# A change to a kernel

A Trainium2 kernel in raw Bass. Each change is traced through the code before it is run; then its result is given, and at the end why.

## The inputs

From the reference program:

~~~python
D_MODEL = 1024
BATCH = 1
SEQ = 512
DEPTH = 1
HEAD_DIM = 64
GROUP_WIDTH = D_MODEL // 4
MIX_WIDTH = 4 * GROUP_WIDTH
N_GROUP_HEADS = GROUP_WIDTH // HEAD_DIM
SHORT_CONV_K = 3
DSWA_CONFIGS = ((128, 1), (512, 4), (2048, 16))
POOL_WINDOWS = (2, 4, 8, 16)
POOL_GROUP = GROUP_WIDTH // len(POOL_WINDOWS)
ROPE_THETA = 500000.0
ROPE_DIM = HEAD_DIM // 4
Q_BLOCK = 128
MEM_LEN = 256
XA_HEADS = 4
XA_HEAD_DIM = D_MODEL // XA_HEADS
D_FF = ((8 * D_MODEL // 3 + 127) // 128) * 128
FFN_CONV_K = 3
RMS_EPS = 1e-6
NEG_INF = -1e30
FORGET_BIAS_INIT = 3.0
N_IN = 3 * GROUP_WIDTH + 3 * GROUP_WIDTH + 3 * GROUP_WIDTH + N_GROUP_HEADS + GROUP_WIDTH
N_MIXERS = 2
N_HYENA_LAYERS = (DEPTH + N_MIXERS - 1) // N_MIXERS
N_NA_LAYERS = DEPTH // N_MIXERS
GRID_W = 64
HY_SHORT_CONV = 3
HY_EMB_DIM = 33
HY_N_BANDS = (HY_EMB_DIM - 1) // 2
HY_FILTER_WIDTH = 64
HY_FAST_DECAY_PCT = 0.3
HY_SLOW_DECAY_PCT = 1.5
HY_DECAY_TARGET = 1e-2
NA_HEADS = 16
NA_KH = 8
NA_KW = 16
def setup_inputs(seed=0):
    out = dict(first_inputs(seed))
    for name, value in second_inputs(seed + 1).items():
        if name != "x":
            out[name + "_2"] = value
    return out
def setup_inputs(seed=0):
    import zlib
    import numpy as np
    out = dict(_drawn_inputs(seed))
    spreads = {}
    factors = {'b_forget': 64.0,
     'pool_scale': 5.553,
     'g_xa': 8.0,
     'g_mem': 8.0,
     'g_ffn': 3.406,
     'norm_mix_2': 3.19,
     'norm_ffn_2': 13.656,
     'norm_final_2': 23.158,
     'hy_b_in_2': 3.112,
     'hy_conv_b_2': 3.36,
     'hy_f_b1_2': 8.0,
     'hy_f_b2_2': 8.0,
     'hy_f_b3_2': 8.0,
     'hy_f_freq_2': 8.0,
     'hy_b_out_2': 27.577}
    for name, (base, spread) in spreads.items():
        noise = np.random.default_rng([zlib.crc32(name.encode()), seed]).standard_normal(out[name].shape)
        drawn = base * np.exp(spread * noise) if base else spread * noise
        out[name] = __import__('jax').numpy.asarray(drawn.astype(out[name].dtype))
    for name, factor in factors.items():
        out[name] = (out[name] * factor).astype(out[name].dtype)
    return out
~~~

## The kernel

This version passes the check below. Parts that the changes do not touch are left out, as marked.

~~~python
from contextlib import ExitStack
import concourse.bass as bass
import numpy as np
from concourse import mybir
F32 = mybir.dt.float32
F32R = mybir.dt.float32r
I32 = mybir.dt.int32
ACT = mybir.ActivationFunctionType
ALU = mybir.AluOpType
AX = mybir.AxisListType
P = 128
D = 1024
T = 512
M = 256
KT = D // P
NT = T // P
HD = 64
FF = 2816
FT = FF // P
FFN_GROUPS = (8, 8, 6)
CHUNK = KT * P
EPS = 1e-6
# ... lines 23 to 30 left out
FFN_ORDER = (2, 0, 1)
FFN_LAST = FFN_ORDER[-1]
FFN_COUNT = {g: sum(FFN_GROUPS[x] for x in FFN_ORDER[:n]) for n, g in enumerate(FFN_ORDER)}
# ... lines 34 to 41 left out
SECTIONS = sections(FFN_ORDER)
FIRST = {}
n_pairs = 0
for name, pairs in SECTIONS:
    FIRST[name] = n_pairs
# ... lines 47 to 53 left out
for name, pairs in sections((0, 1, 2)):
    IN_ORDER[name] = n_pairs
    n_pairs += pairs
def in_dram(g):
    section = [name for name, _ in SECTIONS if FIRST[name] <= g][-1]
    g = IN_ORDER[section] + g - FIRST[section]
    return g + (0 if g < FIRST["v_mem"] else 2 if g < FIRST["w_out"] else 4 if g < FIRST["fold_fwd"] else 10)
VEC = {}
n_cols = 0
for name, cols in [("g_mix", 8), ("g_xa", 8), ("g_mem", 8), ("g_ffn", 8), ("g_final", 8), ("norm_mix_2", 8), ("norm_ffn_2", 8),
                   ("norm_final_2", 8), ("sconv", 6), ("pool_scale", 2), ("ffconv", 3 * 2 * FT), ("hy_conv", 72),
                   ("hy_conv_b", 24), ("hy_b_in", 24), ("hy_skip", 8), ("hy_b_out", 8), ("inv_freq", 1), ("pool_inv", 2),
                   ("pool_edge", 32), ("b_forget", 16), ("neg_t", 8)]:
# ... lines 67 to 76 left out
HALF = T // 2
EC, OS, ES, OC = 0, 2 * (HALF + 1), 2 * (HALF + 1) + T, 4 * HALF + T
def program(nc, a):
    with ExitStack() as ctx:
        base = 16512
        def at(name, shape, dt, offset):
            return nc.alloc_sbuf_tensor_at(name, shape, dt, offset=base + offset)
        def sem(name):
            return ctx.enter_context(nc.semaphore(name))
        KB = 1024
        h = at("h", [P, KT, T], F32, 0)
        op_hi = [at("opA_hi", [P, KT, T], F32R, 16 * KB), at("opB_hi", [P, KT, T], F32R, 48 * KB)]
        op_lo = [at("opA_lo", [P, KT, T], F32R, 32 * KB), at("opB_lo", [P, KT, T], F32R, 64 * KB)]
        raw = at("raw", [P, 2, 2 * CHUNK], F32, 80 * KB)
        w_hi = at("w_hi", [P, 2, 2 * CHUNK], F32R, 96 * KB)
        w_lo = at("w_lo", [P, 2, 2 * CHUNK], F32R, 112 * KB)
# ... lines 93 to 96 left out
        ident = at("ident", [P, P], F32, o); o += 512
        ones = at("ones", [P, P], F32, o); o += 512
        rstd_at = o
        rstd = at("rstd", [P, T], F32, o); o += 2048
        acc_at = o
        acc = at("acc", [P, T], F32, o)
        nyq_row = at("nyq_row", [1, HALF + 1], F32, o); o += 2048
        sq_at = o
        sq = at("sq", [P, 2, T], F32, o)
# ... lines 106 to 113 left out
        rstd_tok = at("rstd_tok", [P, 4], F32, o); o += 32
# ... lines 115 to 180 left out
        nyq_alt = at("nyq_alt", [1, HALF + 2], F32R, rstd_at)
# ... lines 182 to 186 left out
        g_spec = [scores[:, 0:2 * T].rearrange("p (a t) -> p a t", a=2), at("g_spec1", [P, 2, T], F32, c1 + 9 * KB)[:],
                  at("g_spec2", [P, 2, T], F32, c1 + 13 * KB)[:]]
        spec = at("spec", [P, 2, 4, T], F32, c1 + 50 * KB)
        eo_feat = at("eo_feat", [P, KT, T], F32, c1 + 50 * KB)
        nyq = at("nyq", [P, 2, P], F32R, c1 + 17 * KB)
# ... lines 192 to 197 stand in the diff
        g_dram = nc.dram_tensor("g_dram", [2, 4, P, 2 * T], F32, kind="Internal").ap()
        c_dram = nc.dram_tensor("c_dram", [4, T], F32, kind="Internal").ap()
        x_in = [sem(f"x_in{i}") for i in range(4)]
        raw_in = [sem("raw_in0"), sem("raw_in1")]
        vecs_in, small_in, mem_in, first_in = sem("vecs_in"), sem("small_in"), sem("mem_in"), sem("first_in")
# ... lines 203 to 209 left out
        chunk_done, bank_read = sem("chunk_done"), sem("bank_read")
        made_ones = sem("made_ones")
        next_hi, next_lo, squared, summed = sem("next_hi"), sem("next_lo"), sem("squared"), sem("summed")
        norm_sum, norm_mean, norm_root, norm_rstd = sem("norm_sum"), sem("norm_mean"), sem("norm_root"), sem("norm_rstd")
# ... lines 214 to 234 left out
        tapped, conved, gated, act_prod, act_hi, act_lo = (sem(n) for n in (
            "tapped", "conved", "gated", "act_prod", "act_hi", "act_lo"))
        hz_bias, hz_tap, hz_done = sem("hz_bias"), sem("hz_tap"), sem("hz_done")
        st_done, st_hi, st_lo = sem("st_done"), sem("st_hi"), sem("st_lo")
        spec_sum, row_zero = sem("spec_sum"), sem("row_zero")
# ... lines 240 to 246 stand in the diff
        folded, late_half = sem("folded"), sem("late_half")
        fs_done, fs_read, inv_done, inv_read, pn_done, skipped = (sem(n) for n in (
            "fs_done", "fs_read", "inv_done", "inv_read", "pn_done", "skipped"))
        block = ctx.enter_context(nc.Block())
        def vec(name, i=0, n=1):
            return vecs[:, VEC[name] + i:VEC[name] + i + n]
        F_PAIR, I_PAIR = FIRST["fold_fwd"], FIRST["fold_inv"]
        UNITS = [(s, i) for pair in (0, 4, 2, 6) for i in range(NT) for s in (pair, pair + 1)]
# ... lines 255 to 261 left out
        def unit_scores(u):
            start, tiles = (T * (u % 3), UNITS[u][1] + 1) if u < 32 else (M * (u % 4), M // P)
            return scores[:, start:start + tiles * P]
        class Steps:
            def __init__(self, eng, counter):
                self.eng, self.counter, self.n, self.origin = eng, counter, 0, None
            def link(self, ins):
                ins.then_inc(self.counter, 1)
                self.n += 1
                self.eng.wait_ge(self.counter, self.n if self.origin is None else self.origin + self.n)
            def start(self, i, per):
                self.origin, self.per, self.before = i * per, per, self.n
            def end(self, count):
                assert self.n - self.before == self.per, (self.n - self.before, self.per)
                self.origin, self.n = None, self.before + count * self.per
        def load_filter(queue, half):
            cols = slice(half * T, (half + 1) * T)
# ... lines 279 to 284 stand in the diff
                sp.dma_start(h[:, 2 * i:2 * i + 2, :], a["x_t"][:, 2 * i:2 * i + 2, :]).then_inc(x_in[i], 16)
            sp.dma_start(raw[:, 0, 0:CHUNK], a["weights"][0, :, 0:CHUNK]).then_inc(first_in, 16)
            x_pair(0)
            x_pair(1)
            sp.dma_start(raw[:, 0, CHUNK:], a["weights"][0, :, CHUNK:]).then_inc(raw_in[0], 16)
            x_pair(2)
            x_pair(3)
            sp.dma_start(raw[:, 1, :], a["weights"][1]).then_inc(raw_in[1], 16)
            def load_pairs(first, end):
                with sp.Fori(first // 2, end // 2) as m:
                    for p in range(2):
                        sp.wait_ge(lo_ready, 2 * m + (p - 1))
                        sp.dma_start(raw[:, p, :], a["weights"][bass.ds(2 * m + (p + in_dram(first) - first), 1)]
                                     .rearrange("o p n -> p (o n)")).then_inc(raw_in[p], 16)
            load_pairs(2, FIRST["v_mem"])
            sp.wait_ge(s_read, 4)
            for q in range(2):
                sp.dma_start(mid_row_g[:, 2 * q:2 * q + 2, :],
# ... lines 303 to 309 left out
            sp.wait_ge(lo_ready, F_PAIR - 1)
            for q in range(2):
                src = a["weights"][FWD_DRAM + q].rearrange("p (j r n c) -> p j r n c", j=2, r=2, n=4)
                dst = raw[:, 0, q * CHUNK:(q + 1) * CHUNK].rearrange("p (j r n c) -> p j r n c", j=2, r=2, n=2)
                for r in range(2):
                    sp.dma_start(dst[:, :, r], src[:, :, r, 0:2, :]).then_inc(fwd_in, 16)
            def load_spectrum(n):
                sp.dma_start(g_spec[n % 3].rearrange("p a t -> p (a t)"), g_dram[n // 4, n % 4]).then_inc(g_back[n % 3], 16)
            sp.wait_ge(summed, 32)
            for p in range(2):
                sp.wait_ge(g_out[p], 64)
            load_spectrum(0)
            sp.wait_ge(lo_ready, F_PAIR)
            sp.dma_start(raw[:, 1, :], a["weights"][in_dram(I_PAIR + 2)]).then_inc(raw_in[1], 16)
            sp.wait_ge(hz_done, 14)
            load_spectrum(1)
            sp.wait_ge(hz_done, 16)
            load_spectrum(2)
            sp.wait_ge(chunk_done, 2 * F_PAIR)
            for q, f, first, cols, at_col in ((0, 0, 0, HALF + 1, EC), (1, 1, 1, HALF, OS), (0, 1, 1, HALF - 1, ES), (1, 0, 0, HALF, OC)):
                src = a["weights"][INV_DRAM + q].rearrange("p (j f t) -> p j f t", j=2, f=2)[:, :, f, first:first + cols]
                sp.dma_start(inv[:, at_col:at_col + 2 * cols].rearrange("p (j t) -> p j t", j=2), src).then_inc(inv_in, 16)
            sp.wait_ge(lo_ready, F_PAIR + 1)
            sp.dma_start(raw[:, 0, :], a["weights"][in_dram(I_PAIR + 1)]).then_inc(raw_in[0], 16)
            for n in range(3, 8):
                sp.wait_ge(fs_read, n - 2)
                load_spectrum(n)
# ... lines 337 to 342 stand in the diff
            pool.dma_start(gate_w[:], a["gate_w"]).then_inc(small_in, 16)
            pool.dma_start(pos[:], a["positions"]).then_inc(small_in, 16)
            pool.dma_start(feat[:], a["feat"]).then_inc(small_in, 16)
            for rows in (slice(0, 64), slice(64, P)):
                pool.dma_start(mlp_w[rows], a["mlp_w"]).then_inc(small_in, 16)
                pool.dma_start(mlp_b[rows], a["mlp_b"]).then_inc(small_in, 16)
            pool.dma_start(rot[:], a["rot"]).then_inc(small_in, 16)
            pool.dma_start(ident[:], a["ident"]).then_inc(small_in, 16)
# ... lines 351 to 353 left out
            pool.wait_ge(squared, KT)
# ... lines 355 to 367 left out
            def diagonal_keys(head):
                pool.wait_ge(c_keys_in[head % 2], 16 * (head // 2 + 1))
                nc.gpsimd.tensor_tensor(c_diag[head % 2][:].rearrange("p (i t) -> p i t", i=NT),
                                        c_keys[head][:].rearrange("p (i t) -> p i t", i=NT),
                                        diag[:].unsqueeze(1).to_broadcast([P, NT, P]), ALU.add).then_inc(c_diag_made[head % 2], 1)
# ... lines 373 to 434 left out
            pool.wait_ge(norm_rstd, 5)
            pool.dma_start(nyq_row[:], a["weights"][INV_DRAM, 0:1, T:T + HALF + 1]).then_inc(nyq_in, 16)
            for c in range(KT):
                pool.wait_ge(hz_done, c + 1)
                e, o_, x, back = (eo_feat[:, c, 1:HALF], eo_feat[:, c, HALF + 1:T], s_feat[:, c, 1:HALF], s_feat[:, c, T - 1:HALF:-1])
                nc.gpsimd.tensor_tensor(e, x, back, ALU.add)
                nc.gpsimd.tensor_tensor(o_, x, back, ALU.subtract)
                nc.gpsimd.tensor_copy(eo_feat[:, c, 0:1], s_feat[:, c, HALF:HALF + 1])
                nc.gpsimd.tensor_copy(eo_feat[:, c, HALF:HALF + 1], s_feat[:, c, 0:1]).then_inc(folded, 1)
            for n in range(8):
                t, y = spec[:, n % 2], y_spec[n // 4]
# ... lines 446 to 451 stand in the diff
            def split_hi(m, p, first=False, past_fold=False, used=None):
                act.wait_ge(raw_in[p], 16 * m + 16 * (not past_fold))
                if used is not None:
                    act.wait_ge(*used)
                elif not first:
                    act.wait_ge(chunk_done, 4 * m + (2 * p - 2))
                A.copy(w_hi[:, p, :], raw[:, p, :]).then_inc(hi_ready, 1)
            def split_after(g):
                if g + 2 < PIPE:
                    split_hi((g + 2) // 2, g % 2, past_fold=g + 2 > I_PAIR,
                             used={F_PAIR: (fs_done, 8), I_PAIR: (chunk_done, 2 * F_PAIR)}.get(g))
            def root(i, width=T):
                act.wait_ge(norm_mean, i + 1 - (i > 5))
                A.activation(mean[:, 0:width], mean[:, 0:width], ACT.Sqrt).then_inc(norm_root, 1)
# ... lines 466 to 469 left out
            A.copy(w_hi[:, 0, 0:CHUNK], raw[:, 0, 0:CHUNK]).then_inc(hi_first, 1)
            act.wait_ge(vecs_in, 16)
            for k in range(KT):
                act.wait_ge(x_in[k // 2], 16)
                A.activation(op_hi[0][:, k, :], h[:, k, :], ACT.Copy, scale=vec("g_mix", k)).then_inc(next_hi, 1)
            act.wait_ge(raw_in[0], 16)
            A.copy(w_hi[:, 0, CHUNK:], raw[:, 0, CHUNK:]).then_inc(hi_ready, 1)
            for k in range(KT):
                if k >= 2:
                    act.wait_ge(summed, k - 1)
                A.activation(sq[:, k % 2, :], h[:, k, :], ACT.Square).then_inc(squared, 1)
# ... lines 481 to 483 left out
            def raw_copy(c):
                n = ROPE_CHUNKS.index(c)
                act.wait_ge(chunk_done, c + 1)
                if n >= 2:
                    act.wait_ge(misc_done, JOB[f"rot{n - 2}"] + 1)
                A.copy(rope_raw[:, n % 2, :], ps[:, IN_BANK[c], :]).then_inc(raw_copied, 1)
            def v_copy(c):
                n = V_CHUNKS.index(c)
                act.wait_ge(chunk_done, c + 1)
                if n >= 2:
                    act.wait_ge(misc_done, JOB["vt1"] + 1)
                A.copy(v_raw[:, n % 2, :], ps[:, IN_BANK[c], :]).then_inc(v_copied, 1)
# ... lines 496 to 499 left out
            def v_tokens(m, b):
                out, read = job_bank(f"vt{2 * m + b}")
                for i in range(2):
                    last = A.activation(v_tok[:, 2 * b + i, M * m:M * m + M], out[:, i * M:(i + 1) * M], ACT.Copy,
                                        scale=rstd_tok[:, 2 * b + i:2 * b + i + 1])
# ... lines 505 to 592 left out
            def keep_token0(half):
                act.wait_ge(token0_done, half + 1)
                act.wait_ge(*((biased, 15) if half else (s_read, 4)))
                bank = ps[:, 4 if half else 3, :]
# ... lines 597 to 673 left out
            def tail(first, gname, dst, isq, iop):
                for k in range(KT):
                    g = FIRST[first] + k // 2
                    if k % 2 == 1 and k < 6:
                        split_after(g)
                    act.wait_ge(bank_read, 2 * FIRST[first] + k + 1)
                    act.wait_ge(summed, 8 * isq + k - 1)
                    if gname:
                        scale = gvec_first[:, k:k + 1] if gname == "gvec_first" else vec(gname, k)
                        A.activation(op_hi[dst][:, k, :], h[:, k, :], ACT.Copy, scale=scale).then_inc(next_hi, 1)
                    A.activation(sq[:, k % 2, :], h[:, k, :], ACT.Square).then_inc(squared, 1)
                    if gname == "gvec_first":
                        act.wait_ge(summed_next, k + 1)
                        A.activation(sq_next[:, k % 2, :], h[:, k, :], ACT.Square, scale=vec("g_final", k)).then_inc(squared_next, 1)
                split_after(FIRST[first] + 3)
# ... lines 689 to 699 left out
            for u in range(18):
# ... lines 701 to 709 left out
                if u in (3, 4, 8, 9):
                    g, part = FIRST["xo"] + u // 8, (u - 3) % 5
                    cols = slice(part * CHUNK, (part + 1) * CHUNK)
# ... lines 713 to 720 left out
            def ffn_up(section, count, base_tiles, done, gated_only):
                with act.Fori(0, count // 2) as i:
                    for p in range(2):
                        m = FIRST[section] // 2 + i
                        n = 2 * i + (done + p)
                        if not gated_only:
                            split_hi(m + 1, p, past_fold=FIRST[section] > I_PAIR)
                            for j in range(2):
                                act.wait_ge(bank_read, 4 * m + (2 * p + j + 1))
                                A.activation(conv[:, p, j, :], z_pad[:, p, j, 2:2 + T], ACT.Copy,
                                             scale=vecs[:, bass.ds(2 * i + (VEC["ffconv"] + 2 * 2 * FT + j * FT + base_tiles + p), 1)]
# ... lines 732 to 768 left out
            def hy_taps(i, p):
# ... lines 770 to 775 left out
                for j in range(2):
# ... lines 777 to 781 left out
                    A.activation(conv[:, p, j, :], z_pad[:, p, j, 1:1 + T], ACT.Identity,
                                 scale=vecs[:, bass.ds(f + (VEC["hy_conv"] + 24), 1)],
                                 bias=vecs[:, bass.ds(f + VEC["hy_conv_b"], 1)]).then_inc(hz_tap, 1)
            with act.Fori(0, 4) as i:
                for p in range(2):
                    hy_taps(i, p)
            A.activation(acc_next[:], acc_next[:], ACT.Sqrt).then_inc(norm_root, 1)
            for q in range(4):
                hy_taps(4 + q // 2, q % 2)
                for n in (2 * q, 2 * q + 1):
                    act.wait_ge(st_done, n + 1)
                    A.copy(op_hi[1][:, n, :], ps[:, 4 + n % 4, :]).then_inc(st_hi, 1)
            def row_zero_products(half):
                act.wait_ge(spec_sum, 8 * half + 2)
                for f in range(2):
                    A.copy(y_spec[half][0:1, f, :], spec[0:1, 0, f, :]).then_inc(row_zero, 1)
            def even_part(c):
# ... lines 799 to 801 left out
                A.activation(hy_val_feat[:, c % 4, 0:HALF + 1], ps[:, 4 + c % 4, HALF - 1:T], ACT.Copy,
                             scale=filter_norm[:, c:c + 1]).then_inc(pn_done, 1)
            def hyena_out_hi(c):
                act.wait_ge(hy_val, c + 1)
                A.copy(op_hi[1][:, c, :], hy_val_feat[:, c % 4, :]).then_inc(u_hi, 1)
            def nyquist_hi(half):
                act.wait_ge(fs_read, 6 + half)
                act.wait_ge(row_zero, 2 * half + 2)
                A.copy(y_nyq[half][:, 0, :], y_spec[half][0:1, 1, :]).then_inc(y_nyq_hi, 1)
# ... lines 811 to 814 left out
            A.activation(nyq_alt[:, 0:1], ones[0:1, 0:1], ACT.Copy, scale=0.0).then_inc(nyq_row_made, 1)
            A.copy(nyq_alt[:, 1:HALF + 2], nyq_row[:]).then_inc(nyq_row_made, 1)
# ... lines 817 to 819 left out
            split_after(F_PAIR)
            split_after(I_PAIR)
# ... lines 822 to 826 left out
            tail("hy_out", "norm_ffn_2", 0, 4, 4)
            root(6)
            for g in FFN_ORDER:
                ffn_up(f"up2_{g}", FFN_GROUPS[g], 8 * g, FFN_COUNT[g], 1)
                if g != FFN_LAST:
# ... lines 832 to 843 stand in the diff
            S = Steps(dve, vstep)
            def split_lo(m, p):
                dve.wait_ge(hi_ready, 2 * m + (p + 1))
                V.tensor_tensor(w_lo[:, p, :], raw[:, p, :], w_hi[:, p, :].bitcast(F32), ALU.subtract).then_inc(lo_ready, 1)
            def split_after(g):
                if g + 2 < PIPE:
                    split_lo((g + 2) // 2, g % 2)
            def split_pair(g):
                split_lo(g // 2, g % 2)
            def product(c):
                dve.wait_ge(chunk_done, c + 1)
            def evac(c, out, scale=None, width=T, bank=None):
                product(c)
                bank = c % 4 if bank is None else bank
                if scale is None:
                    return V.tensor_tensor(out, ps[:, bank, 0:width], rstd[:, 0:width], ALU.mult).then_inc(bank_read, 1)
                return V.scalar_tensor_tensor(out, ps[:, bank, 0:width], scale, rstd[:, 0:width], ALU.mult,
                                              ALU.mult).then_inc(bank_read, 1)
# ... lines 862 to 865 left out
            def finish_norm(i, src, width=T):
                V.tensor_scalar(mean[:, 0:width], src, 1.0 / D, EPS, ALU.mult, ALU.add).then_inc(norm_mean, 1)
                dve.wait_ge(norm_root, i + 1)
                V.reciprocal(rstd[:, 0:width], mean[:, 0:width]).then_inc(norm_rstd, 1)
                dve.wait_ge(norm_rstd, i + 1 - (i > 5))
            def lo_part(out, src, hi):
                return V.tensor_tensor(out, src, hi.bitcast(F32), ALU.subtract)
            V.memset(ones[:], 1.0).then_inc(made_ones, 1)
            S.link(V.memset(acc[:], 0.0))
            dve.wait_ge(hi_first, 1)
            V.tensor_tensor(w_lo[:, 0, 0:CHUNK], raw[:, 0, 0:CHUNK], w_hi[:, 0, 0:CHUNK].bitcast(F32), ALU.subtract).then_inc(lo_first, 1)
            dve.wait_ge(vecs_in, 16)
            for k in range(KT):
                dve.wait_ge(next_hi, k + 1)
                V.scalar_tensor_tensor(op_lo[0][:, k, :], h[:, k, :], vec("g_mix", k), op_hi[0][:, k, :].bitcast(F32),
                                       ALU.mult, ALU.subtract).then_inc(next_lo, 1)
            dve.wait_ge(hi_ready, 1)
            V.tensor_tensor(w_lo[:, 0, CHUNK:], raw[:, 0, CHUNK:], w_hi[:, 0, CHUNK:].bitcast(F32), ALU.subtract).then_inc(lo_ready, 1)
            for k in range(KT):
                if k == 4:
                    split_lo(0, 1)
                dve.wait_ge(squared, k + 1)
                V.tensor_tensor(acc[:], acc[:], sq[:, k % 2, :], ALU.add).then_inc(summed, 1)
                dve.wait_ge(summed, k + 1)
# ... lines 890 to 893 left out
            V.tensor_reduce(group_sum[:], ident[:].rearrange("p (r c) -> p c r", r=4), AX.X, ALU.add).then_inc(gate_folded, 1)
            V.tensor_copy(feat[:, T:T + 1], feat[:, HALF:HALF + 1]).then_inc(patched, 1)
            V.tensor_copy(vec("neg_t", NT)[0:1], vec("neg_t", HALF // P)[0:1]).then_inc(patched, 1)
            split_pair(2)
            bank, read = job_bank("norm")
# ... lines 899 to 922 left out
            bank, read = job_bank("gates")
# ... lines 924 to 932 left out
            def mlp_args(layer):
                bank, read = job_bank(f"mlp{layer}")
# ... lines 935 to 950 left out
            bank, read = job_bank("norm_mem")
# ... lines 952 to 961 left out
            def rope_sin_part(n):
                bank, read = job_bank(f"rot{n}")
# ... lines 964 to 998 left out
            bank, read = job_bank("c_tok")
            V.tensor_scalar(c_neg[:].rearrange("p i h -> p (i h)"), bank[:, 0:16], -1.0, None, ALU.mult).then_inc(read, 1)
            bank, read = job_bank("c_row")
# ... lines 1002 to 1048 left out
            def pool_lo(j):
                bank, read = job_bank(f"pool{j}")
# ... lines 1051 to 1172 left out
            def tail(first, gname, dst, isq, iop, bias_name=None):
                S.link(V.memset(acc[:], 0.0))
                for k in range(KT):
                    c = 2 * FIRST[first] + k
                    if bias_name:
                        S.link(V.scalar_tensor_tensor(h[:, k, :], h[:, k, :], vec("g_final", k), first_scale[:], ALU.mult, ALU.mult))
                    product(c)
                    if bias_name:
                        V.scalar_tensor_tensor(h[:, k, :], ps[:, c % 4, :], vec(bias_name, k), h[:, k, :], ALU.add,
                                               ALU.add).then_inc(bank_read, 1)
                    else:
                        V.tensor_tensor(h[:, k, :], ps[:, c % 4, :], h[:, k, :], ALU.add).then_inc(bank_read, 1)
                    if k % 2 == 1 and k < 6:
                        split_after(c // 2)
                    if gname:
                        scale = gvec_first[:, k:k + 1] if gname == "gvec_first" else vec(gname, k)
                        dve.wait_ge(next_hi, 8 * iop + k + 1)
                        V.scalar_tensor_tensor(op_lo[dst][:, k, :], h[:, k, :], scale, op_hi[dst][:, k, :].bitcast(F32), ALU.mult,
                                               ALU.subtract).then_inc(next_lo, 1)
                    dve.wait_ge(squared, 8 * isq + k + 1)
                    V.tensor_tensor(acc[:], acc[:], sq[:, k % 2, :], ALU.add).then_inc(summed, 1)
                    dve.wait_ge(summed, 8 * isq + k + 1)
                split_after(FIRST[first] + 3)
            def norm(i):
                dve.wait_ge(norm_sum, i - 1)
                finish_norm(i, ps[:, 7, :])
# ... lines 1199 to 1206 left out
            def split_quarter(g, n):
                cols = slice(n * T, (n + 1) * T)
# ... lines 1209 to 1345 left out
            def hyena_value(c):
# ... lines 1347 to 1351 left out
                V.scalar_tensor_tensor(y[:, 1:HALF], odd[:, HALF - 2::-1], filter_norm[:, c:c + 1], y[:, 1:HALF],
                                       ALU.mult, ALU.add).then_inc(inv_read, 1)
                dve.wait_ge(inv_read, c + 1)
                V.scalar_tensor_tensor(y, s_feat[:, c, :], vec("hy_skip", c), y, ALU.mult, ALU.add).then_inc(skipped, 1)
                dve.wait_ge(skipped, c + 1)
                V.tensor_tensor(y, y, x0_feat[:, c, :], ALU.mult).then_inc(hy_val, 1)
            def hyena_out_lo(c):
                dve.wait_ge(u_hi, c + 1)
                lo_part(op_lo[1][:, c, :], hy_val_feat[:, c % 4, :], op_hi[1][:, c, :]).then_inc(u_lo, 1)
# ... lines 1361 to 1369 left out
            V.engine_nop().then_inc(bank_read, 4)
            for c in range(KT):
                if c == 4:
                    split_after(F_PAIR)
# ... lines 1374 to 1376 left out
                if c == 6:
                    dve.wait_ge(inv_done, 8)
                    split_after(I_PAIR)
            hyena_out_lo(KT - 1)
            tail("hy_out", "norm_ffn_2", 0, 4, 4, bias_name="hy_b_out")
            norm(6)
            def gate_up(section, count, done):
                with dve.Fori(0, count // 2) as i:
                    for p in range(2):
                        m = FIRST[section] // 2 + i
                        n = 2 * i + (done + p)
                        for j in range(2):
                            product(4 * m + (2 * p + j))
                            V.tensor_tensor(z_pad[:, p, j, 0:T], ps[:, 2 * p + j, :], rstd[:], ALU.mult).then_inc(bank_read, 1)
                        split_lo(m + 1, p)
                        dve.wait_ge(bank_read, 4 * m + (2 * p + 2))
                        dve.wait_ge(gated, n + (FT + 1))
                        V.tensor_tensor(conv[:, p, 1, :], conv[:, p, 0, :], z_pad[:, p, 1, 0:T], ALU.mult).then_inc(act_prod, 1)
                        dve.wait_ge(act_hi, n + (FT + 1))
                        lo_part(op_lo[1][:, bass.ds(2 * i + p, 1), :].rearrange("p a t -> p (a t)"), conv[:, p, 1, :],
                                op_hi[1][:, bass.ds(2 * i + p, 1), :].rearrange("p a t -> p (a t)")).then_inc(act_lo, 1)
            for g in FFN_ORDER:
# ... lines 1399 to 1409 stand in the diff
            def weight(part, p, j, k):
                return part[:, p, j * CHUNK + k * P:j * CHUNK + (k + 1) * P]
            def passes(out, w, x, start, stop, mixed=False):
                W.matmul(out, w[0], x[0], start=start, stop=False, skip_group_check=mixed)
                W.matmul(out, w[0], x[1], start=False, stop=False, skip_group_check=mixed)
                return W.matmul(out, w[1], x[0], start=False, stop=stop, skip_group_check=mixed)
            def pair_ready(g):
                pe.wait_ge(lo_ready, g + 1)
            def chunk(p, j, x, out, ks=range(KT), n_k=KT, operand=None, count=0):
                for k in ks:
                    if operand is not None:
                        pe.wait_ge(operand, count + k + 1)
                    last = passes(out, (weight(w_hi, p, j, k), weight(w_lo, p, j, k)), (x[0][:, k, :], x[1][:, k, :]),
                                  k == 0, k == n_k - 1)
                return last
            def gemm(section, x, n_k=KT, operand=None, count=0, norms=(), wide=2, late=2, pairs=None, begun=False, free=None):
                def chunk_norms(at_chunk):
                    for c, which in norms:
                        if c == at_chunk:
                            norm_matmul(which)
                m = FIRST[section] // 2
                early = n_k - late
                for part in () if begun else (range(early), range(early, n_k)):
                    for c in range(wide):
                        p, j = c // 2, c % 2
                        if part[0] == 0:
                            if j == 0:
                                pe.wait_ge(lo_ready, 2 * m + p + 1)
                            pe.wait_ge(bank_read, 4 * m + c - 3 if free is None else free)
                        last = chunk(p, j, x, ps[:, c, :], part, n_k, operand if c == 0 else None, count)
                        if part[0]:
                            last.then_inc(chunk_done, 1)
                            chunk_norms(c)
                for c in () if begun else range(wide, 4):
                    p, j = c // 2, c % 2
                    if j == 0:
                        pe.wait_ge(lo_ready, 2 * m + p + 1)
# ... lines 1447 to 1453 stand in the diff
                        for j in range(2):
                            pe.wait_ge(bank_read, 4 * m + (2 * p + j - 3))
                            chunk(p, j, x, ps[:, 2 * p + j, :], range(n_k), n_k).then_inc(chunk_done, 1)
            X = [(op_hi[0], op_lo[0]), (op_hi[1], op_lo[1])]
            def norm_matmul(isq, bank=7):
                pe.wait_ge(summed, 8 * isq + 8)
                W.matmul(ps[:, bank, :], ones[:], acc[:], start=True, stop=True).then_inc(norm_sum, 1)
                if isq == 3:
                    pe.wait_ge(summed_next, KT + 2)
                    W.matmul(ps[:, 6, :], ones[:], acc_next[:], start=True, stop=True).then_inc(norm_sum, 1)
# ... lines 1464 to 1476 left out
            def in_chunk(c, part=range(KT)):
                q, j = c // 2, c % 2
                if part[0] == 0:
                    if c == 0:
                        pe.wait_ge(lo_first, 1)
                    elif j == 0 or c == 1:
                        pair_ready(q)
                    for signal, count in IN_FREE.get(c, ()):
                        pe.wait_ge(signal, count)
                last = chunk(q % 2, j, X[0], ps[:, IN_BANK[c], :], part, operand=next_lo if c == 0 else None)
                if part[-1] == KT - 1:
                    last.then_inc(chunk_done, 1)
            def mlp(layer):
# ... lines 1490 to 1495 left out
                for d, rows in enumerate((slice(0, 64), slice(64, P))):
# ... lines 1497 to 1528 left out
            bank = job_bank("gates")
# ... lines 1530 to 1638 left out
            def filter_size(half):
# ... lines 1640 to 1643 left out
                for t in range(4):
                    last = W.matmul(out[:, t:t + 1], acc[:, t * P:(t + 1) * P], ones[:, 0:1], start=True, stop=True,
                                    skip_group_check=True)
# ... lines 1647 to 1686 left out
            def filter_spectrum(t):
                half, j = t // 4, t % 4
                bank = 2 * (t % 2)
# ... lines 1690 to 1719 left out
            def xq_half(n):
                q, j, part = n // 4, n % 4 // 2, n % 2
# ... lines 1722 to 1727 left out
                last = chunk(g % 2, j, X[0], ps[:, c % 4, :], range(4 * part, 4 * part + 4), operand=next_lo if n < 4 else None,
                             count=8)
# ... lines 1730 to 1831 left out
            def inverse(half):
                y = y_spec[half]
                for c in range(4):
                    cs = slice(c * P, (c + 1) * P)
                    bank = ps[:, 4 + c, :]
                    if half:
                        pe.wait_ge(inv_read, c + 1)
                    for q in range(4):
# ... lines 1840 to 1844 left out
                        if q == 0:
                            first = W.matmul(bank[:, HALF - 1:T], y_re, inv[:, EC:EC + HALF + 1], start=True, stop=False,
                                             skip_group_check=True)
                            if half and c == 0:
                                first.then_inc(chunk_done, 4)
                        elif q == 1:
                            W.matmul(bank[:, HALF - 1:T], y_re, inv[:, EC + HALF + 1:EC + 2 * (HALF + 1)], start=False, stop=False,
                                     skip_group_check=True)
                        else:
                            at_e, at_o = OS + (q - 2) * HALF, OC + (q - 2) * HALF
                            W.matmul(bank[:, 0:HALF], y_re, inv[:, at_o + HALF - 1:at_o - 1:-1], start=False, stop=False,
                                     skip_group_check=True)
                            W.matmul(bank[:, HALF:T], y_im, inv[:, at_e:at_e + HALF], start=False, stop=False,
                                     skip_group_check=True)
                        if q < 2:
                            at_o = ES + q * (HALF - 1)
                            W.matmul(bank[:, 0:HALF - 1], y_im, inv[:, at_o + HALF - 2:at_o - 1:-1], start=False, stop=False,
                                     skip_group_check=True)
                    if c == 0:
                        pe.wait_ge(y_nyq_lo, half + 1)
                    for part in range(2):
                        last = W.matmul(bank[:, HALF - 2:T], y_nyq[half][:, part, cs], nyq_alt[:], start=False, stop=part == 1,
                                        skip_group_check=True)
                    last.then_inc(inv_done, 1)
            pair_ready(F_PAIR)
            pe.wait_ge(bank_read, 2 * F_PAIR)
# ... lines 1871 to 1873 left out
            pe.wait_ge(hi_ready, I_PAIR + 1)
            pe.wait_ge(nyq_row_made, 2)
            pe.wait_ge(st_lo, 8)
            inverse(0)
            inverse(1)
# ... lines 1879 to 1886 stand in the diff
    n_fft = 2 * T
    freqs = np.concatenate([2 * np.arange(T // 2), 2 * np.arange(T // 2) + 1])
    angle = 2 * np.pi * ((freqs[:, None] * pos[None, :]) % n_fft) / n_fft
    re, im = np.cos(angle), -np.sin(angle)
    im[0] = np.cos(np.pi * pos)
# ... lines 1892 to 1914 left out
    tokens = np.arange(P)[:, None] + P * np.arange(NT)[None, :]
# ... lines 1916 to 1918 left out
    for tile in range(2):
        for part in range(2):
            window = (2, 4, 8, 16)[2 * tile + part]
            edge[64 * part:64 * part + 64, tile] = 1.0 / np.minimum(np.arange(16) + 1, window)
            inv_window[64 * part:64 * part + 64, tile] = 1.0 / window
    f32 = lambda x: np.ascontiguousarray(x, dtype=np.float32)
    return {"re": f32(re.T), "im": f32(im.T), "inv_re": f32(inv_re), "inv_im": f32(inv_im), "feat": f32(feat),
            "masks": f32(np.stack([dilated, causal])), "rot": f32(rot), "inv_freq": f32(inv_freq[:, None]),
            "neg_t": f32(neg_t), "edge": f32(edge.reshape(P, 32)), "inv_window": f32(inv_window),
            "tri": f32(np.arange(P)[:, None] <= np.arange(T)[None, :]), "ident": f32(np.eye(P))}
def by_tile(v):
    return v.reshape(-1, P).T
def chunk_of(w, tile, n_k=KT):
    out = np.zeros((P, KT, P), w.dtype)
    out[:, :n_k] = w[:, tile * P:(tile + 1) * P].reshape(n_k, P, P).transpose(1, 0, 2)
    return out.reshape(P, CHUNK)
def kernel(**inputs):
# ... lines 1936 to 1940 left out
    def take(w, tiles, n_k=KT):
        chunks.extend(chunk_of(w, i, n_k) for i in tiles)
    def forward(tiles=range(4)):
# ... lines 1944 to 1978 left out
    cols = {name: by_tile(v[name][0]) for name in ("g_mix", "g_xa", "g_mem", "g_ffn", "norm_mix_2", "norm_ffn_2", "pool_scale")}
    cols["g_final"] = by_tile(v["g_final"])
    cols["norm_final_2"] = by_tile(v["norm_final_2"])
# ... lines 1982 to 1988 left out
    cols["b_forget"] = np.broadcast_to(np.tile(v["b_forget"][0], 4), (P, 16))
    for name, key in (("inv_freq", "inv_freq"), ("pool_inv", "inv_window"), ("pool_edge", "edge"), ("neg_t", "neg_t")):
        cols[name] = const[key]
# ... lines 1992 to 1994 left out
        at = 64 * (i % 2)
# ... lines 1996 to 2018 left out
~~~

## The check

Each version is built for the chip and then run in the instruction-level simulator with its race detector on. The run must end, and the outputs must be finite and agree with the reference within bounds. A version can fail by a data race, a semaphore race, a deadlock, NaN or inf, wrong values, a read of memory that it has not written, or a refusal by the build. The simulator fills memory that was never written with NaN and refuses most reads of bytes that still belong to an earlier tile. The race detector takes semaphore waits and drains, with what follows from them, as order. Queue order serves between TensorE's matmuls and transposes, except in the row-tile case below; on another engine it does not order a compute instruction's write after an earlier compute instruction's read, whatever the distance. It also counts as data races, when nothing orders them, two engines on one PSUM bank and 32-partition quadrant, reads included; two matmuls from different row tiles of one tiling mode into one bank and quadrant; and two Pool instructions in which different Q7 cores both read or both write the same 16 partitions, the cores being counted from each operand's start partition. A wait on an engine's compute instruction covers its earlier compute instructions. Most reads of SBUF or PSUM bytes last written under another tensor's name are refused, padding included.

## Change 1, to the kernel above

~~~diff
--- before.py
+++ after.py
@@ -192,6 +192,9 @@
         ones_r = at("ones_r", [P, P], F32R, c1 + 8320)
         mid_row = at("mid_row", [1, 4, P], F32, c1 + 42 * KB)
         hy_val_feat = at("hy_val_feat", [P, 4, T], F32, c1)
+        last_diag = at("last_diag", [P, NT, P], F32, 20 * KB)
+        last_rows = at("last_rows", [P, T], F32, 22 * KB)
+        first_out = at("first_out", [P, 2, T], F32, 16 * KB)
         sq_next = at("sq_next", [P, 2, T], F32, c1 + 44 * KB)
         acc_next = at("acc_next", [P, T], F32, c1 + 48 * KB)
         ps = ctx.enter_context(nc.psum_tensor("ps", [P, 8, T], F32))
@@ -240,7 +243,7 @@
         squared_next, summed_next, gen_acc, acc_zero = sem("squared_next"), sem("summed_next"), sem("gen_acc"), sem("acc_zero")
         hy_val, u_hi, u_lo = sem("hy_val"), sem("u_hi"), sem("u_lo")
         first_rstd = sem("first_rstd")
-        out_made, stored = sem("out_made"), sem("stored")
+        out_made, out_pool, stored, last_ready = sem("out_made"), sem("out_pool"), sem("stored"), sem("last_ready")
         fwd_in, inv_in, nyq_in, mid_in = sem("fwd_in"), sem("inv_in"), sem("nyq_in"), sem("mid_in")
         fwd_patched, inv_patched, nyq_cleared = sem("fwd_patched"), sem("inv_patched"), sem("nyq_cleared")
         nyq_row_made, y_nyq_hi, y_nyq_lo = sem("nyq_row_made"), sem("y_nyq_hi"), sem("y_nyq_lo")
@@ -279,6 +282,7 @@
             for rows in (slice(0, 64), slice(64, P)):
                 queue.dma_start(f_out[rows], a["f_out"][:, :, cols]).then_inc(late_in[half], 16)
             queue.dma_start(decay[:], a["decay"][:, :, cols]).then_inc(late_in[half], 16)
+        LAST_CHUNK, LAST_SQ, LAST_SUM, LAST_MEAN, LAST_ROOT, LAST_RSTD = 2 * FIRST[f"down2_{FFN_LAST}"] + KT, 48, 6, 7, 8, 7
         @block.sync
         def _(sp):
             def x_pair(i):
@@ -337,6 +341,12 @@
             load_pairs(I_PAIR + 3, FIRST[f"up2_{FFN_ORDER[0]}"])
             for g in FFN_ORDER:
                 load_pairs(FIRST[f"up2_{g}"], FIRST[f"down2_{g}"] + 4)
+            for n in range(2):
+                cols = slice(n * HALF, (n + 1) * HALF)
+                for q in range(1, 4):
+                    sp.wait_ge(out_made, 6 * n + 2 * q)
+                    sp.dma_start(a["out"][:, 2 * q:2 * q + 2, cols], h[:, 2 * q:2 * q + 2, cols]).then_inc(stored, 16)
+            sp.wait_ge(stored, 128)
         @block.gpsimd
         def _(pool):
             pool.wait_ge(x_in[2], 16)
@@ -446,6 +456,12 @@
                 pool.wait_ge(fs_read, n + 1)
                 nc.gpsimd.tensor_tensor(y[:, 2 * (n % 4), :], t[:, 0, :], t[:, 1, :], ALU.subtract).then_inc(spec_sum, 1)
                 nc.gpsimd.tensor_tensor(y[:, 2 * (n % 4) + 1, :], t[:, 2, :], t[:, 3, :], ALU.add).then_inc(spec_sum, 1)
+            pool.wait_ge(last_ready, 2)
+            for n in range(2):
+                cols = slice(n * HALF, (n + 1) * HALF)
+                pool.wait_ge(last_ready, n + 3)
+                for k in range(2):
+                    nc.gpsimd.tensor_tensor(first_out[:, k, cols], first_out[:, k, cols], last_rows[:, cols], ALU.mult).then_inc(out_pool, 1)
         @block.scalar
         def _(act):
             A = nc.scalar
@@ -832,12 +848,32 @@
                     ffn_down(f"down2_{g}")
             act.wait_ge(norm_rstd, 6)
             A.activation(mean[:, 0:1], mean[:, 0:1], ACT.Sqrt)
-            tail(f"down2_{FFN_LAST}", None, None, 5, None)
-            root(7)
-            for q in range(4):
-                act.wait_ge(out_made, 2 * q + 2)
-                act.dma_start(a["out"][:, 2 * q:2 * q + 2, :], h[:, 2 * q:2 * q + 2, :]).then_inc(stored, 16)
-            act.wait_ge(stored, 64)
+            for k in range(KT - 1):
+                g = FIRST[f"down2_{FFN_LAST}"] + k // 2
+                if k % 2 == 1 and k < 6:
+                    split_after(g)
+                act.wait_ge(bank_read, 2 * FIRST[f"down2_{FFN_LAST}"] + k + 1)
+                act.wait_ge(summed, 40 + k - 1)
+                A.activation(sq[:, k % 2, :], h[:, k, :], ACT.Square).then_inc(squared, 1)
+                if k < 2:
+                    A.activation(first_out[:, k, :], h[:, k, :], ACT.Copy, scale=vec("norm_final_2", k)).then_inc(last_ready, 1)
+            act.wait_ge(summed, 46)
+            act.wait_ge(bank_read, LAST_CHUNK)
+            A.activation(sq[:, 1, 0:HALF], h[:, KT - 1, 0:HALF], ACT.Square).then_inc(squared, 1)
+            act.wait_ge(norm_mean, LAST_MEAN)
+            A.activation(rstd_tok[:, 0:2], rstd_tok[:, 0:2], ACT.Sqrt).then_inc(norm_root, 1)
+            act.wait_ge(bank_read, LAST_CHUNK + 1)
+            A.activation(sq[:, 1, HALF:T], h[:, KT - 1, HALF:T], ACT.Square).then_inc(squared, 1)
+            act.wait_ge(norm_sum, LAST_SUM + 2)
+            A.copy(last_rows[:, 0:HALF], ps[:, 1, 0:HALF]).then_inc(last_ready, 1)
+            act.wait_ge(norm_mean, LAST_MEAN + 1)
+            A.activation(rstd_tok[:, 2:4], rstd_tok[:, 2:4], ACT.Sqrt).then_inc(norm_root, 1)
+            act.wait_ge(out_pool, 2)
+            act.dma_start(a["out"][:, 0:2, 0:HALF], first_out[:, :, 0:HALF]).then_inc(stored, 16)
+            act.wait_ge(norm_sum, LAST_SUM + 5)
+            A.copy(last_rows[:, HALF:T], ps[:, 2, 0:HALF]).then_inc(last_ready, 1)
+            act.wait_ge(out_pool, 4)
+            act.dma_start(a["out"][:, 0:2, HALF:T], first_out[:, :, HALF:T]).then_inc(stored, 16)
         @block.vector
         def _(dve):
             V = nc.vector
@@ -1399,11 +1435,51 @@
                 gate_up(f"up2_{g}", FFN_GROUPS[g], FFN_COUNT[g])
                 if g != FFN_LAST:
                     down(f"down2_{g}")
-            tail(f"down2_{FFN_LAST}", None, None, 5, None)
-            norm(7)
-            for k in range(KT):
-                V.scalar_tensor_tensor(h[:, k, :], h[:, k, :], vec("norm_final_2", k), rstd[:], ALU.mult,
-                                       ALU.mult).then_inc(out_made, 1)
+            S.link(V.memset(acc[:], 0.0))
+            for k in range(KT - 1):
+                c = 2 * FIRST[f"down2_{FFN_LAST}"] + k
+                product(c)
+                V.tensor_tensor(h[:, k, :], ps[:, c % 4, :], h[:, k, :], ALU.add).then_inc(bank_read, 1)
+                if k % 2 == 1 and k < 6:
+                    split_after(c // 2)
+                dve.wait_ge(squared, 40 + k + 1)
+                V.tensor_tensor(acc[:], acc[:], sq[:, k % 2, :], ALU.add).then_inc(summed, 1)
+                dve.wait_ge(summed, 40 + k + 1)
+            dve.wait_ge(chunk_done, LAST_CHUNK)
+            V.tensor_tensor(h[:, KT - 1, 0:HALF], ps[:, 3, 0:HALF], h[:, KT - 1, 0:HALF], ALU.add).then_inc(bank_read, 1)
+            dve.wait_ge(squared, LAST_SQ)
+            V.tensor_tensor(acc[:, 0:HALF], acc[:, 0:HALF], sq[:, 1, 0:HALF], ALU.add).then_inc(summed, 1)
+            def last_moments(n):
+                dve.wait_ge(norm_sum, LAST_SUM + 3 * n)
+                V.tensor_scalar(rstd_tok[:, 2 * n:2 * n + 2], ps[:, 7 if n == 0 else 0, 0:2], 1.0 / D, EPS, ALU.mult,
+                                ALU.add).then_inc(norm_mean, 1)
+            def last_factors(n):
+                dve.wait_ge(norm_root, LAST_ROOT + n)
+                V.reciprocal(rstd_tok[:, 2 * n:2 * n + 2], rstd_tok[:, 2 * n:2 * n + 2]).then_inc(norm_rstd, 1)
+                dve.wait_ge(norm_rstd, LAST_RSTD + 3 * n)
+                for i in range(2 * n, 2 * n + 2):
+                    V.tensor_scalar(last_diag[:, i, :], ident[:], rstd_tok[:, i:i + 1], None, ALU.mult).then_inc(norm_rstd, 1)
+            def last_scale(n, tiles):
+                for k in tiles:
+                    part = h[:, k, n * HALF:(n + 1) * HALF]
+                    V.scalar_tensor_tensor(part, part, vec("norm_final_2", k), ps[:, 5 + n, 0:HALF], ALU.mult,
+                                           ALU.mult).then_inc(out_made, 1)
+            last_moments(0)
+            last_factors(0)
+            dve.wait_ge(chunk_done, LAST_CHUNK + 1)
+            V.tensor_tensor(h[:, KT - 1, HALF:T], ps[:, 4, 0:HALF], h[:, KT - 1, HALF:T], ALU.add).then_inc(bank_read, 1)
+            dve.wait_ge(norm_sum, LAST_SUM + 1)
+            last_scale(0, (2, 3))
+            last_moments(1)
+            last_scale(0, (4,))
+            last_factors(1)
+            last_scale(0, (5, 6))
+            dve.wait_ge(bank_read, LAST_CHUNK)
+            last_scale(0, (7,))
+            dve.wait_ge(norm_sum, LAST_SUM + 4)
+            last_scale(1, (2, 3, 4, 5, 6))
+            dve.wait_ge(bank_read, LAST_CHUNK + 1)
+            last_scale(1, (7,))
         @block.tensor
         def _(pe):
             W = nc.tensor
@@ -1447,7 +1523,10 @@
                     pe.wait_ge(bank_read, 4 * m + c - 3)
                     chunk(p, j, x, ps[:, c, :], range(n_k), n_k).then_inc(chunk_done, 1)
                     chunk_norms(c)
-                with pe.Fori(1, (dict(SECTIONS)[section] if pairs is None else pairs) // 2) as i:
+                pairs = dict(SECTIONS)[section] if pairs is None else pairs
+                if pairs == 2:
+                    return
+                with pe.Fori(1, pairs // 2) as i:
                     m = FIRST[section] // 2 + i
                     for p in range(2):
                         pe.wait_ge(lo_ready, 2 * m + (p + 1))
@@ -1879,8 +1958,43 @@
             gemm("hy_out", X[1], operand=u_lo, wide=4, late=4, free=2 * I_PAIR)
             for n, g in enumerate(FFN_ORDER):
                 gemm(f"up2_{g}", X[0], operand=None if n else next_lo, count=32, norms=() if n else [(0, 4)])
-                gemm(f"down2_{g}", X[1], n_k=FFN_GROUPS[g], operand=act_lo, count=FT + FFN_COUNT[g], wide=3)
-            norm_matmul(5)
+                gemm(f"down2_{g}", X[1], n_k=FFN_GROUPS[g], operand=act_lo, count=FT + FFN_COUNT[g], wide=3,
+                     pairs=2 if g == FFN_LAST else None)
+            m = FIRST[f"down2_{FFN_LAST}"] // 2 + 1
+            n_k = FFN_GROUPS[FFN_LAST]
+            for c in range(3):
+                p, j = c // 2, c % 2
+                if j == 0:
+                    pair_ready(2 * m + p)
+                pe.wait_ge(bank_read, 4 * m + c - 3)
+                chunk(p, j, X[1], ps[:, c, :], range(n_k), n_k).then_inc(chunk_done, 1)
+            def last_half(n, ks):
+                cols = slice(n * HALF, (n + 1) * HALF)
+                for k in ks:
+                    last = passes(ps[:, 3 + n, 0:HALF], (weight(w_hi, 1, 1, k), weight(w_lo, 1, 1, k)),
+                                  (op_hi[1][:, k, cols], op_lo[1][:, k, cols]), k == 0, k == n_k - 1)
+                return last
+            def token_sums(bank, at_i, x, i, start, stop):
+                return W.matmul(ps[:, bank, at_i:at_i + 1], x[:, i * P:(i + 1) * P], ones[:, 0:1], start=start, stop=stop,
+                                skip_group_check=True)
+            def last_factors(n):
+                pe.wait_ge(norm_rstd, LAST_RSTD + 3 * n + 2)
+                for bank in (5 + n, 1 + n):
+                    W.matmul(ps[:, bank, 0:HALF], ones[:], last_diag[:, 2 * n:2 * n + 2, :], start=True, stop=True).then_inc(norm_sum, 1)
+            pe.wait_ge(bank_read, 4 * m)
+            last_half(0, range(n_k)).then_inc(chunk_done, 1)
+            last_half(1, range(5))
+            pe.wait_ge(summed, LAST_SQ)
+            token_sums(7, 0, acc, 0, True, True)
+            token_sums(7, 1, acc, 1, True, True).then_inc(norm_sum, 1)
+            last_half(1, range(5, n_k)).then_inc(chunk_done, 1)
+            last_factors(0)
+            pe.wait_ge(squared, LAST_SQ + 1)
+            for i in range(2):
+                token_sums(0, i, acc, 2 + i, True, False)
+                last = token_sums(0, i, sq[:, 1, :], 2 + i, False, True)
+            last.then_inc(norm_sum, 1)
+            last_factors(1)
 def constants():
     f64 = np.float64
     pos = np.arange(T)
~~~

### Trace

1. Hunks in order.
   - Names: `last_diag` (20 KB, 2048 bytes), `last_rows` (22 KB, 2048 bytes), `first_out` (16 KB, 4096 bytes).
   - Semaphores: `out_pool` and `last_ready` added; `LAST_*` constants added.
   - SP: six output DMAs for tiles 2-7, in halves of 256 columns, and a wait for `stored` 128.
   - Pool: multiplies `first_out` by `last_rows`.
   - ACT: the tail is unrolled; tile 7 comes in halves, root on `rstd_tok`, copies of banks 1 and 2, two output DMAs.
   - DVE: unrolled tail, per-token moments, reciprocals, diagonals, scaling from banks 5 and 6.
   - PE: `gemm` may return after one double pair; then chunks in banks 0-2, halves in 3 and 4, sums in 7 and 0, broadcasts in 5, 1, 6, 2.

2. Bytes under the new names. `op_hi[0]` spans 16-32 KB at 2 KB per tile, so `first_out` covers tiles 0-1, `last_diag` tile 2, `last_rows` tile 3. Can any still be read? X[0] is read last by the `up2` gemm of g=1; `down2` uses X[1]. Write F for `FIRST["down2_1"]`. ACT writes `first_out` after `bank_read` 2F+1, which DVE posts after `chunk_done` 2F+1, a matmul later than every X[0] read. DVE's own reads of `op_hi[0]` precede `next_lo`, which PE waited for. DVE writes `last_diag` after the same `chunk_done`. All three areas are free.

3. First writer before reader. `first_out` tiles 0 and 1 are fully written by ACT, with `last_ready` 1 and 2. `last_rows[:, 0:HALF]` is written before `last_ready` 3, the other half before 4. Diagonals 0,1 come before `norm_rstd` 9 and diagonals 2,3 before 12. Each matmul reads only its own two, so no byte is met under an old name.

4. PE chunks. FFN_LAST is 1, so n_k = 8. `gemm` with pairs=2 issues chunks 2F..2F+3 and returns. No other call has two pairs. Now m = F/2+1: c=0 waits `lo_ready` 2m+1 and `bank_read` 4m-3 = 2F+1; c=2 waits `lo_ready` 2m+2 and 2F+3. Seven chunks give `chunk_done` 2F+7. The half in bank 3 waits `bank_read` 2F+4, exactly chunk 3's evacuation, and gives 2F+8 = LAST_CHUNK. The half in bank 4 gives LAST_CHUNK+1. Its k runs 0..4, then 5..7, start at 0 and stop at 7. Matmuls to bank 7 in between do not clear bank 4's bits, since a first matmul clears only its own bank (the Trainium skill, PSUM page).

5. The removed `tail` also called `split_after(F+3)`. If `PIPE` let it, that would split pair F+5, while SP loads only to `FIRST["down2_1"] + 4`. PIPE's definition is left out, but no printed load supplies such a pair. The k=1 and k=3 calls split F+2 and F+3, both kept on ACT and DVE.

6. Sums of squares. `summed` starts at 40; k=0..6 bring 47 and the half of tile 7 brings 48 = LAST_SQ. ACT posts `squared` 48 and 49. `sq[:, 1]` last held k=5, whose read is `summed` 46, and ACT waits 46. The left columns of `acc` include tile 7. The right columns stop at tile 6, and PE adds `sq[:, 1, HALF:]` as the second matmul of each group, after `squared` 49. That gives the full sum. In bank 0 the start of i=1 clears bits, not column 0's finished data.

7. Counters against the old constants. The old norm(7) waited `norm_sum` 6, `norm_mean` 7, `norm_root` 8, `norm_rstd` 7.
   - `norm_sum`: bank 7 sums 6, bank 5 is 7, bank 1 is 8, bank 0 sums 9, bank 6 is 10, bank 2 is 11. DVE waits 6, 7, 9, 10; ACT waits 8, 11. Each is the producer needed.
   - `norm_rstd`: reciprocal 7, diagonals 8, 9; then 10, 11, 12. PE waits 9 and 12.
   - `norm_mean` 7, 8 and `norm_root` 8, 9 pair up.

8. Bank conflicts. PE's writes to banks 0, 1, 2 follow `summed` 48, which DVE posts after evacuating chunks 4, 5, 6. During DVE's reads of bank 5, PE touches 1, 0, 6, 2. ACT reads bank 1 only after 8 and bank 2 only after 11. DVE reads bank 0 after 9, when PE has moved to 6. Banks 3, 4 and 7 are not written again after their reads. Old readers of 4-7 belong to the hyena stage and norm(6), before later `bank_read` posts. No pair meets.

9. Same-engine hazards on DVE. Could `last_scale` read tile 2 before its write landed? ACT's square waited on `bank_read`, and DVE waited on `squared`, which closes it for tiles 2-6 and ACT's reads too. Tile 7 left: explicit `bank_read` LAST_CHUNK, and `squared` 48 was waited. Tile 7 right: `bank_read` LAST_CHUNK+1, while ACT's read is covered through `norm_sum` 10, after PE's wait for `squared` 49. The in-place `rstd_tok` chain waits `norm_root`, then `norm_rstd` before the scalar read. `acc` k=7 follows the wait for `summed` 47, and its memset follows norm(6)'s wait for `norm_sum`.

10. Deadlock walk. ACT: square 48, root 8, square 49 (needs DVE's right half, after `last_factors(0)`, which needs root 8). Then `norm_sum` 8, which needs only `norm_rstd` 9. Then root 9 needs `norm_mean` 8, from `norm_sum` 9, from `squared` 49 already posted. PE's last wait, 12, needs root 9. ACT's `out_pool` 2 needs `last_ready` 3, posted earlier. Every wait points backward.

11. Pool and output. Both operands start at partition 0 in SBUF, so each core keeps its partitions; the halves are disjoint. `out_made` order for n=0 is tiles 2,3,4,5,6,7, and SP waits 2, 4, 6. For n=1 it waits 8, 10, 12. `stored` totals 6·16 + 2·16 = 128, so its one wait can pass only when everything has landed.

12. Values and operands. `ones`ᵀ times a diagonal gives each token's factor on all partitions. The moving operand is [P,2,128] against a [P,256] output: 256 columns, within one bank. The Trainium skill does not say whether the builder compares ranks. DVE takes one PSUM input per instruction. Tiles 0-1 are h·norm_final_2·rstd, as before.

13. Weighing. No fault emerges. The riskiest new access is the reuse of `op_hi[0]` bytes by `first_out`, closed by `act.wait_ge(bank_read, 2 * FIRST[...] + k + 1)`. Residual doubt lies in the operand's shape and hidden aliases. The forecast is a pass.

Verdict before the run: it passes the check (chance of passing: 86 in 100).

### Result

The version passed the check. It also gave the right result on a Trainium2 chip.

## Why change 1 passed

A near version failed with a data race:

~~~text
PsumBankConflict: PSUM bank conflict (core 0): Activation READ(ps) and the earlier DVE READ(ps) both use PSUM bank 5, partitions 0-31, and nothing orders them: the earlier instruction is DVE instruction #1153 and engine Activation is only synchronized with DVE instructions through #1151.
[cut]
~~~

From that version to this one:

~~~diff
--- before.py
+++ after.py
@@ -865,12 +865,12 @@
             act.wait_ge(bank_read, LAST_CHUNK + 1)
             A.activation(sq[:, 1, HALF:T], h[:, KT - 1, HALF:T], ACT.Square).then_inc(squared, 1)
-            act.wait_ge(norm_sum, LAST_SUM + 1)
-            A.copy(last_rows[:, 0:HALF], ps[:, 5, 0:HALF]).then_inc(last_ready, 1)
+            act.wait_ge(norm_sum, LAST_SUM + 2)
+            A.copy(last_rows[:, 0:HALF], ps[:, 1, 0:HALF]).then_inc(last_ready, 1)
             act.wait_ge(norm_mean, LAST_MEAN + 1)
             A.activation(rstd_tok[:, 2:4], rstd_tok[:, 2:4], ACT.Sqrt).then_inc(norm_root, 1)
             act.wait_ge(out_pool, 2)
             act.dma_start(a["out"][:, 0:2, 0:HALF], first_out[:, :, 0:HALF]).then_inc(stored, 16)
-            act.wait_ge(norm_sum, LAST_SUM + 3)
-            A.copy(last_rows[:, HALF:T], ps[:, 6, 0:HALF]).then_inc(last_ready, 1)
+            act.wait_ge(norm_sum, LAST_SUM + 5)
+            A.copy(last_rows[:, HALF:T], ps[:, 2, 0:HALF]).then_inc(last_ready, 1)
             act.wait_ge(out_pool, 4)
             act.dma_start(a["out"][:, 0:2, HALF:T], first_out[:, :, HALF:T]).then_inc(stored, 16)
@@ -1451,5 +1451,5 @@
             V.tensor_tensor(acc[:, 0:HALF], acc[:, 0:HALF], sq[:, 1, 0:HALF], ALU.add).then_inc(summed, 1)
             def last_moments(n):
-                dve.wait_ge(norm_sum, LAST_SUM + 2 * n)
+                dve.wait_ge(norm_sum, LAST_SUM + 3 * n)
                 V.tensor_scalar(rstd_tok[:, 2 * n:2 * n + 2], ps[:, 7 if n == 0 else 0, 0:2], 1.0 / D, EPS, ALU.mult,
                                 ALU.add).then_inc(norm_mean, 1)
@@ -1477,5 +1477,5 @@
             dve.wait_ge(bank_read, LAST_CHUNK)
             last_scale(0, (7,))
-            dve.wait_ge(norm_sum, LAST_SUM + 3)
+            dve.wait_ge(norm_sum, LAST_SUM + 4)
             last_scale(1, (2, 3, 4, 5, 6))
             dve.wait_ge(bank_read, LAST_CHUNK + 1)
@@ -1980,5 +1980,6 @@
             def last_factors(n):
                 pe.wait_ge(norm_rstd, LAST_RSTD + 3 * n + 2)
-                W.matmul(ps[:, 5 + n, 0:HALF], ones[:], last_diag[:, 2 * n:2 * n + 2, :], start=True, stop=True).then_inc(norm_sum, 1)
+                for bank in (5 + n, 1 + n):
+                    W.matmul(ps[:, bank, 0:HALF], ones[:], last_diag[:, 2 * n:2 * n + 2, :], start=True, stop=True).then_inc(norm_sum, 1)
             pe.wait_ge(bank_read, 4 * m)
             last_half(0, range(n_k)).then_inc(chunk_done, 1)
~~~

The easiest place to break is the broadcast of the per-token factors. DVE and ACT both need them from PSUM at about the same time: DVE in `last_scale`, and ACT to fill `last_rows` for Pool, which cannot access PSUM.

The near version had one broadcast matmul per half. ACT's `ps[:, 5, 0:HALF]` and DVE's `ps[:, 5 + n, 0:HALF]` then read one bank with no wait between the two readers. Its message names exactly that: an Activation READ and a DVE READ on bank 5, with Activation synchronized only through DVE #1151 while the reader is #1153. The pair is likely ACT's copy and the second `last_scale(0, (2, 3))` read. The message gives the rule, and the Trainium skill's PSUM page counts reads against reads on one bank and quadrant as a collision.

Here `for bank in (5 + n, 1 + n):` writes the same product twice. DVE keeps banks 5 and 6; ACT reads banks 1 and 2. The extra increments are renumbered throughout: `norm_sum` runs 6 (bank 7 sums), 7 (bank 5), 8 (bank 1), 9 (bank 0 sums), 10 (bank 6), 11 (bank 2). DVE waits for 6, 7, 9 and 10, ACT for 8 and 11. Banks 1 and 2 were emptied by DVE before `summed` 48, which PE waits for.

The trace in hindsight. The forecast was right. Step 8 decided it by giving ACT banks 1 and 2 and DVE banks 5 and 6; step 7 supplied the matching `norm_sum` counts. Step 13 ranked the `first_out` reuse as the riskiest access, while the near run shows that the shared broadcast bank was one that really broke. Step 5 rested on the left-out `PIPE`. Step 4's remark on other two-pair calls and step 8's account of the old readers of banks 4-7 rested partly on left-out lines. The result settles the open doubt about the [P,2,128] moving operand against a 256-column output, and it shows no hidden alias that the check catches. The chip result was right too.

To carry over. When a PSUM result gains a second reader on another engine, check that the two reads are ordered or use different banks, since unordered reads of one bank and quadrant collide; then recount every wait on the semaphore that the extra matmul increments.
